# A change to a kernel

A Trainium2 kernel in raw Bass. Each change is traced through the code before it is run; then its result is given, and at the end why.

## The inputs

From the reference program:

~~~python
D_MODEL = 1024
BATCH = 1
SEQ = 1024
DEPTH = 1
DEC_BATCH = 1
DEC_SEQ = 64
PAST_LEN = 2048
CHUNK = 64
Q_BLOCK = 128
MIX_WIDTH = D_MODEL
DIFF_WIDTH = MIX_WIDTH // 2
SB_WIDTH = MIX_WIDTH - DIFF_WIDTH
DIFF_HEADS = 4
DIFF_QK_DIM = 64
DIFF_V_DIM = DIFF_WIDTH // DIFF_HEADS
DIFF_QK_WIDTH = DIFF_HEADS * 2 * DIFF_QK_DIM
SB_HEADS = 8
SB_HEAD_DIM = SB_WIDTH // SB_HEADS
IN_WIDTH = 2 * DIFF_QK_WIDTH + DIFF_WIDTH + 3 * SB_WIDTH
D_FF = -(-8 * D_MODEL // (3 * 256)) * 256
RMS_EPS = 1e-6
NEG_INF = -1e30
kernel_name = 'hymba_diff_stickbreak_stream_step'
_drawn_inputs = setup_inputs
def setup_inputs(seed: int = 0) -> dict:
    key = jax.random.key(seed)
    ks = jax.random.split(key, 20)
    f32 = jnp.float32
    nrm = lambda k, shape, scale: jax.random.normal(k, shape, f32) * scale
    return {
        'x_prompt': nrm(ks[0], (BATCH, SEQ, D_MODEL), 1.0),
        'x_sample': nrm(ks[1], (DEC_BATCH, DEC_SEQ, D_MODEL), 1.0),
        'cache_diff_k': nrm(ks[2], (DEPTH, DEC_BATCH, PAST_LEN, DIFF_HEADS, 2 * DIFF_QK_DIM), 1.0),
        'cache_diff_v': nrm(ks[3], (DEPTH, DEC_BATCH, PAST_LEN, DIFF_HEADS, DIFF_V_DIM), 1.0),
        'cache_sb_k': nrm(ks[4], (DEPTH, DEC_BATCH, PAST_LEN, SB_HEADS, SB_HEAD_DIM), 1.0),
        'cache_sb_v': nrm(ks[5], (DEPTH, DEC_BATCH, PAST_LEN, SB_HEADS, SB_HEAD_DIM), 1.0),
        'norm_attn_g': 1.0 + nrm(ks[6], (DEPTH, D_MODEL), 0.02),
        'w_in': nrm(ks[7], (DEPTH, D_MODEL, IN_WIDTH), D_MODEL ** -0.5),
        'lambda_q1': nrm(ks[8], (DEPTH, DIFF_QK_DIM), 0.1),
        'lambda_k1': nrm(ks[9], (DEPTH, DIFF_QK_DIM), 0.1),
        'lambda_q2': nrm(ks[10], (DEPTH, DIFF_QK_DIM), 0.1),
        'lambda_k2': nrm(ks[11], (DEPTH, DIFF_QK_DIM), 0.1),
        'diff_subln_g': 1.0 + nrm(ks[12], (DEPTH, DIFF_V_DIM), 0.02),
        'w_out': nrm(ks[13], (DEPTH, MIX_WIDTH, D_MODEL), MIX_WIDTH ** -0.5),
        'norm_ffn_g': 1.0 + nrm(ks[14], (DEPTH, D_MODEL), 0.02),
        'w_gate': nrm(ks[15], (DEPTH, D_MODEL, D_FF), D_MODEL ** -0.5),
        'w_up': nrm(ks[16], (DEPTH, D_MODEL, D_FF), D_MODEL ** -0.5),
        'w_down': nrm(ks[17], (DEPTH, D_FF, D_MODEL), D_FF ** -0.5),
        'norm_final_g': 1.0 + nrm(ks[18], (D_MODEL,), 0.02),
    }
def setup_inputs(seed=0):
    import zlib
    import numpy as np
    out = dict(_drawn_inputs(seed))
    spreads = {}
    factors = {'norm_attn_g': 2.734,
     'lambda_k1': 8.0,
     'lambda_q2': 8.0,
     'diff_subln_g': 6.046,
     'norm_ffn_g': 4.566,
     'norm_final_g': 8.402,
     'cache_diff_k': 8.0,
     'cache_diff_v': 8.0}
    for name, (base, spread) in spreads.items():
        noise = np.random.default_rng([zlib.crc32(name.encode()), seed]).standard_normal(out[name].shape)
        drawn = base * np.exp(spread * noise) if base else spread * noise
        out[name] = __import__('jax').numpy.asarray(drawn.astype(out[name].dtype))
    for name, factor in factors.items():
        out[name] = (out[name] * factor).astype(out[name].dtype)
    return out
~~~

## The kernel

This version passes the check below. Parts that the changes do not touch are left out, as marked.

~~~python
import itertools
import math
from contextlib import ExitStack
import concourse.bass as bass
from concourse import mybir
F32 = mybir.dt.float32
F32R = mybir.dt.float32r
ALU = mybir.AluOpType
ACT = mybir.ActivationFunctionType
AX = mybir.AxisListType
P = 128
CHUNK = 64
EPS = 1e-6
# ... lines 14 to 19 stand in the diff
    n = seq // P
    return [i for r in range(n // 2) for i in (r, n // 2 + r)] + [n]
# ... lines 22 to 24 left out
def norm_rows_act(nc, act, src, junk, sumsq, done, count):
    if count:
        act.wait_ge(done, count)
    nc.scalar.activation(junk, src, ACT.Square, accum_out=sumsq).then_inc(done, 1)
# ... lines 29 to 32 left out
def project(nc, t):
    dec, seq = t["dec"], t["seq"]
    tiles = token_tiles(seq, dec)
    NT = len(tiles)
    D = t["x_prompt"].shape[1]
    KD = D // P
    HK = KD // 2
    HT = seq // 2
    TT = HT // P
    order = list(range(TT)) + [NT - 1] + list(range(TT, NT - 1))
    rows = [tiles[i] for i in order]
    SAMPLE = TT
    NPROD = 7
    NG = t["w_in"].shape[1] // (2 * BANK)
    M = NPROD * NG
# ... lines 48 to 51 left out
    for _ in range(NG - 1):
        b11, b21, b12, b22, t2 = PLACES[-1]
        PLACES.append((b11, t2, b12, b21, b22))
    n_parts = [[("n", p, j) for j in range(2)] for p in range(TT + 1)]
    later = [(side, n) for n in range(4, M) for side in "ab"]
# ... lines 57 to 65 stand in the diff
    copy_order = [("p1", 0, r) for r in range(TT)]
    copy_order += [x for g in range(NG) for x in
                   ([("p1", g, r) for r in range(TT)] if g else []) + [("sample", 2 * g)] +
                   [("p5", g, r) for r in range(TT)] + [("sample", 2 * g + 1)]]
    high, low, sum_of, copy_of = ({what: n + 1 for n, what in enumerate(order_of)}
                                  for order_of in (high_order, low_order, sum_order, copy_order))
    with ExitStack() as ctx:
        def sbuf(name, shape, dtype=F32):
            return ctx.enter_context(nc.sbuf_tensor(name, shape, dtype))
        def psum(name, shape):
            return ctx.enter_context(nc.psum_tensor(name, shape, F32))
        def sem(name):
            return ctx.enter_context(nc.semaphore(name))
        a_raw = sbuf("a_raw", [P, 7, HK, HT])
# ... lines 80 to 86 left out
        s_out = t["s_out"]
# ... lines 88 to 95 left out
        ps_s = psum("ps_s", [P, 3, BANK])
# ... lines 97 to 99 left out
        g_loaded = sem("g_loaded")
# ... lines 101 to 103 left out
        turned = sem("turned")
        n_raw = sem("n_raw")
        highs_done = sem("highs_done")
        lows_done = sem("lows_done")
# ... lines 108 to 111 left out
        summed = sem("summed")
        steps_cleared = sem("steps_cleared")
        steps_loaded, steps_stored = t["steps_loaded"], t["steps_stored"]
        steps_made = sem("steps_made")
        stored = t["stored"]
# ... lines 117 to 122 stand in the diff
        def factors(n):
            g, q = divmod(n, NPROD)
            b11, b21, b12, b22, t2 = (w_raw[:, s] for s in PLACES[g])
            return ((a11, b11), (a12, b21), (s1, b11), (s2, t2), (s3, b12), (a22, b21), (s4, b22))[q]
        def landed(g, b):
# ... lines 128 to 137 left out
        def adds(n, r, last=True):
# ... lines 139 to 141 left out
        def wait_product(eng, n):
            eng.wait_ge(projected, done(n, TT - 1))
# ... lines 144 to 151 left out
        def _(sp):
# ... lines 153 to 175 left out
            for p in range(NT):
                if p:
                    load_x(p)
                if p == 0:
                    sp.dma_start(g_sb, t["norm_attn_g"].partition_broadcast(P)).then_inc(g_loaded, 16)
                for part in ((0,), (1, 2, 3))[p] if p < 2 else ():
                    k = slice(2 * (part % 2), 2 * (part % 2) + 2)
                    c = t["groups"][0] * BANK
                    sp.dma_start(w_raw[:, part // 2, k], w_in[:, 2 * part:2 * part + 2, c:c + BANK]) \
                        .then_inc(w_first_loaded[part], 16)
# ... lines 186 to 220 stand in the diff
                    load_w(g + 1, 1)
                    load_w(g + 1, 2)
                    load_w(g + 1, 3)
                if g == 0:
# ... lines 225 to 233 stand in the diff
        @block.gpsimd
        def _(pool):
            for p in range(NT):
                n = rows[p][1]
# ... lines 238 to 262 left out
        def _(act):
# ... lines 264 to 297 left out
            def store(g, upper, r):
                act.wait_ge(added, adds(NPROD * g + (5 if upper else 6), r))
                if g == TURNED:
                    dst = t["queries_T"][1 - upper][r * P:(r + 1) * P, upper * HT:(upper + 1) * HT]
                else:
                    dst = t["proj_out"][2 * g + 1 - upper][0][upper * HT + r * P:upper * HT + (r + 1) * P, :]
                act.dma_start(dst, out_sb[:, r]).then_inc(stored[r], 16)
# ... lines 305 to 309 left out
            def high_a(n, cols=slice(None)):
                wait_product(act, n - 2)
                nc.scalar.copy(slot(n)[0][:, :, cols], factors(n)[0][:, :, cols]).then_inc(highs_done, 1)
            def high_b(n):
# ... lines 314 to 317 left out
                else:
                    act.wait_ge(*landed(g, {0: 0, 1: 1, 6: 3}[q]))
                nc.scalar.copy(slot(n)[2], factors(n)[1]).then_inc(highs_done, 1)
# ... lines 321 to 326 stand in the diff
            turned_out(0)
            square(1)
# ... lines 329 to 360 left out
            for n in range(2, M):
                g, q = divmod(n, NPROD)
                for r in range(TT):
                    if q == 0:
                        copy_1(g, r)
# ... lines 366 to 372 stand in the diff
                if n + 2 < M:
                    if n + 2 in (4, 6):
# ... lines 375 to 381 left out
        def _(dve):
# ... lines 383 to 391 left out
            def low_n(p):
                t0, n = rows[p]
                for j in range(2):
                    dve.wait_ge(highs_done, high["n", p, j])
                    if p == SAMPLE:
                        hi, lo = (s_parts[:, j * HK:(j + 1) * HK, a:a + n] for a in (0, n))
                    else:
                        hi, lo = (x[:, :, t0:t0 + n] for x in slot(j)[0:2])
# ... lines 400 to 459 left out
            def add(n, r):
# ... lines 461 to 474 left out
                elif q == 4:
                    dve.wait_ge(added, adds(n - 1, r))
                    if g:
                        dve.wait_ge(stored[r], 32 * g)
# ... lines 479 to 484 left out
                else:
# ... lines 486 to 491 stand in the diff
            norm(0)
# ... lines 493 to 496 left out
            for k in (2, 3):
                nc.vector.tensor_copy(slot(0)[2][:, k], w_raw[:, 0, k]).then_inc(lows_done, 1)
            for k in (2, 3):
                dve.wait_ge(lows_done, low["own", k])
                _, _, hi, lo = slot(0)
# ... lines 502 to 543 left out
            low_sum(3, 3)
            sum_3()
# ... lines 546 to 554 stand in the diff
                    low_a(n + 2, ("a", n + 2))
                    low_b(n + 2)
# ... lines 557 to 563 left out
                if n == 8:
                    dve.wait_ge(g_loaded, 80)
                    for j in range(2):
                        nc.vector.tensor_tensor_reduce(lam_prod[:, j], lambdas[:, 2 * j], lambdas[:, 2 * j + 1], 1.0, 0.0,
                                                       ALU.mult, ALU.add, t["lam"][:, j:j + 1]).then_inc(t["lam_dve"], 1)
        @block.tensor
        def _(pe):
            def turn(p, j):
                n = rows[p][1]
                pe.wait_ge(normed, p + 1)
                if p:
                    pe.wait_ge(n_raw, 2 * (p - 1) + j + 1)
                out = ps_s[:, j].rearrange("p (k n) -> p k n", n=P)
# ... lines 577 to 582 stand in the diff
                cols = slice(r * P, (r + 1) * P)
                if n // NPROD == TURNED:
# ... lines 585 to 640 left out
            for n in range(2, M):
                g, q = divmod(n, NPROD)
                for r in range(TT):
                    if r == TT - 1 and q in (0, 1, 4, 6):
                        multiply_sample(n)
                    if n in (2, 3):
                        pe.wait_ge(lows_done, low[("s1", "s2")[n - 2], r])
                    if r == 0:
                        pe.wait_ge(lows_done, low["b", n])
                    res = free_bank(n, r)
                    for k in range(HK):
                        if n == 2 and r == 0 and k == 2:
                            turn(8, 0)
# ... lines 654 to 659 stand in the diff
    landed = t["m_loaded"][i % 2]
    sp.dma_start(t["md"][0:n, i % 2], t["mixed"][t0:t0 + n, 0:half]).then_inc(landed, 16)
    sp.dma_start(t["ms_raw"][:, i % 2, :, 0:n],
                 t["mixedT"].rearrange("(k p) n -> p k n", p=P)[:, :, t0:t0 + n]).then_inc(landed, 16)
    if t0 == t["seq"]:
        sp.dma_start(t["m1"], t["mixed1"][t0:t0 + n, :]).then_inc(landed, 16)
def norm_heads_dve(nc, dve, t, i):
    NT = t["seq"] // P + 1
# ... lines 668 to 695 left out
    NT = t["seq"] // P + 1
# ... lines 697 to 701 left out
def attend(nc, t):
    seq, dec, past = t["seq"], t["dec"], t["past"]
    NU, ND, SPU = 8, 4, 5
    NSTEP, SB0 = NU * SPU, ND * SPU
    LIVE = past + dec
    KW = seq + LIVE
    NB = seq // P
# ... lines 709 to 716 stand in the diff
    RAW, RING, ZS, AT, LAG, POS = 6, 4, 4, 4, 2, 5
    SCORE, EXP, JOIN = 3, 2, 1
    PP = 4 * P
# ... lines 720 to 726 stand in the diff
        return SPU - 1 if is_diff(x) else 2
    def is_sample(x):
        return x % SPU == sample_place(x)
    def is_diff(x):
        return x < SB0
    def parts(x):
# ... lines 733 to 736 left out
    def segments(n):
        ends = list(range(BANK, n, BANK)) + [n]
# ... lines 739 to 749 left out
    def groups(x):
        sizes = (4, 4, 3, 3, 3) if is_sample(x) else (3, 3, 3) if is_diff(x) else (4, 4, 4, 4, 2)
        ends = list(itertools.accumulate(sizes))
# ... lines 753 to 763 left out
    pieces = [("q", "new", 0, 0), ("k", "new", 0, 0), ("q", "new", PP, PP), ("k", "new", PP, PP),
              ("qk", "sample", 0, seq + past)]
    pieces += [("k", "cache", r, seq + r) for r in range(0, past, PP)]
    assert len(pieces) == PREPS
# ... lines 768 to 774 stand in the diff
    vpieces = [("new", r, PP, r // P) for r in range(0, seq, PP)]
    vpieces += [("cache", r, PP, NB + r // P) for r in range(0, past, PP)] + [("sample", 0, dec, VT - 1)]
    assert len(vpieces) == VPIECES
    KD = t["w_out"].shape[0] // P
    w_out = t["w_out"].rearrange("(k p) (j n) -> p k j n", p=P, n=BANK)
# ... lines 780 to 787 left out
        for s, slots in enumerate(SLICES):
# ... lines 789 to 796 left out
        for kind, table in (("prep", prep_at), ("shift", shift_at), ("wout", wout_at)):
# ... lines 798 to 803 left out
    def q_scale(u):
        return QSCALE / SLOPES[u] if u < ND else QSCALE
    def source(u, kind, where):
        side = "d" if u < ND else "s"
        return t[f"{where}_{side}{kind}"][:, (u % ND) * P:(u % ND + 1) * P]
# ... lines 809 to 817 stand in the diff
        if kind == "prep":
            return 2 if pieces[piece[1]][0] == "qk" else 1
# ... lines 820 to 824 left out
    for e, (kind, piece) in enumerate(raw_list):
        raw_landed.append((raw_landed[e - RAW] if e >= RAW else 0) + 16 * raw_loads(kind, piece))
    t["raw_final"] = {slot_of(e): raw_landed[e] for e in range(len(raw_list))}
    with ExitStack() as ctx:
        def sbuf(name, shape, dtype=F32):
            return ctx.enter_context(nc.sbuf_tensor(name, shape, dtype))
        def psum(name, shape):
# ... lines 832 to 849 stand in the diff
        lam = t["lam"]
        z_arena = sbuf("z", [P, ZS, SLOT])
# ... lines 852 to 864 left out
        raw_loaded = t["raw_loaded"]
# ... lines 866 to 872 left out
        zeroed = sem("zeroed")
# ... lines 874 to 881 left out
        prep_lo = sem("prep_lo")
# ... lines 883 to 901 left out
        def _(sp):
            def load_raw(e):
# ... lines 904 to 920 left out
                slot, landed = raw[:, slot_of(e)], raw_loaded[slot_of(e)]
# ... lines 922 to 924 left out
                elif kind == "prep":
                    u, j = piece
                    what, where, r, _ = pieces[j]
# ... lines 928 to 930 left out
                    elif what == "q":
                        src = t["queries_T"][u // ND][u % ND * P:(u % ND + 1) * P, r:r + PP]
                        sp.dma_start(slot.rearrange("p a b -> p (a b)"), src).then_inc(landed, 16)
                    else:
                        src = source(u, what, where)[r:r + PP, :].rearrange("(i p) n -> p i n", p=P)
                        sp.dma_start(slot, src).then_inc(landed, 16)
                else:
                    u, j = piece
                    where, r, rows, _ = vpieces[j]
                    src = source(u, "v", where)
                    if where == "sample":
# ... lines 942 to 948 stand in the diff
                            .then_inc(landed, 16)
                    else:
                        sp.dma_start(slot, src[r - 1:r + PP - 1, :].rearrange("(i p) n -> p i n", p=P)) \
                            .then_inc(landed, 16)
            def load_values(u):
                if u >= 2:
                    sp.wait_ge(a_used, grp0[SPU * (u - 1)])
                for j, (where, r, rows, place) in enumerate(vpieces):
                    landed = v_near[u % 2] if j < 2 else v_far[u % 2]
                    src = source(u, "v", where)[r:r + rows, :]
                    if u >= ND and where == "cache":
                        src = t["cache_steps"][r:r + rows, (u - ND) * P:(u - ND + 1) * P]
                    if rows >= P:
                        sp.dma_start(v[u % 2][:, place:place + rows // P],
                                     src.rearrange("(i p) n -> p i n", p=P)).then_inc(landed, 16)
                    else:
                        sp.dma_start(v[u % 2][0:rows, place], src).then_inc(landed, 16)
                if u >= ND:
                    if u >= ND + 2:
                        sp.wait_ge(o_done, SPU * (u - 1))
                    last = source(u, "v", "new").rearrange("(b p) n -> p n b", p=P)[P - 1]
                    sp.dma_start(v_last[u % 2][:, 0:NB], last, allow_slow_non_contiguous=True).then_inc(v_last_loaded[u % 2], 16)
                    sp.dma_start(v_last[u % 2][:, NB:NB + 1],
                                 source(u, "v", "sample")[dec - 1:dec, :].rearrange("r n -> n r"),
                                 allow_slow_non_contiguous=True) \
                        .then_inc(v_last_loaded[u % 2], 16)
            def store(x, only=None):
                u = x // SPU
                col = u * P
                sp.wait_ge(o_done, x + 1)
                o, landed = o_sb[:, x % 4], o_stored[x % 4]
                for r, (b, _, _) in enumerate(parts(x)):
                    if only is not None and r != only:
                        continue
                    tok = b * P
                    if is_sample(x) and is_diff(x):
                        sp.dma_start(t["mixed"][tok:tok + dec, col:col + P], o[0:dec, 0:P]).then_inc(landed, 16)
                        sp.dma_start(t["mixed1"][tok:tok + dec, col:col + P], o[dec:P, 0:P]).then_inc(landed, 16)
                    elif is_sample(x):
                        row = (u - ND) * P
                        for a in HALVES:
                            sp.dma_start(t["mixedT"][row + a:row + a + CHUNK, tok:tok + dec],
                                         o[a:a + CHUNK, 0:dec]).then_inc(landed, 16)
                    elif is_diff(x):
                        sp.dma_start(t["mixed"][tok:tok + P, col:col + P], o[:, r * P:(r + 1) * P]) \
                            .then_inc(landed, 16)
                    else:
                        row = (u - ND) * P
                        sp.dma_start(t["mixedT"][row:row + P, tok:tok + P], o[:, r * P:(r + 1) * P]) \
                            .then_inc(landed, 16)
            for slot in range(7):
                sp.wait_ge(t["stored"][slot], t["stored_qk"][slot])
# ... lines 1001 to 1003 left out
            for i in iterations:
# ... lines 1005 to 1011 stand in the diff
                if i == NSTEP - 3:
# ... lines 1013 to 1028 left out
        def _(pool):
            nc.gpsimd.memset(lowest[:], 0.0).then_inc(tables, 1)
            nc.gpsimd.iota(near[:], [[-1, seq]], base=seq - P, channel_multiplier=1,
                           allow_small_or_imprecise_dtypes=True).then_inc(tables, 1)
            for k, a in enumerate(HALVES):
# ... lines 1034 to 1039 stand in the diff
                nc.gpsimd.tensor_scalar(lowest[:, x % 4], lowest[:, x % 4], SLOPES[x // SPU], 0.0, ALU.mult,
                                        ALU.add).then_inc(lowest_scaled, 1)
# ... lines 1042 to 1058 left out
                scale_lowest(x)
            make_masks()
# ... lines 1061 to 1067 stand in the diff
                if u >= 2 and j == 0:
                    act.wait_ge(scored, seg0[SPU * (u - 1)])
                if what == "q":
                    e = raw_of["prep", piece]
                    act.wait_ge(raw_loaded[slot_of(e)], raw_landed[e])
                    src = raw[:, slot_of(e)].rearrange("p a b -> p (a b)")
                else:
                    act.wait_ge(prep_turned, turned_count(piece))
                    src = ps_z[:, bank_of["prep", piece] % RING]
                if what == "k":
                    nc.scalar.copy(kT_hi[u % 2][:, place:place + PP], src).then_inc(prep_hi, 1)
                elif what == "q":
                    nc.scalar.activation(qT_hi[u % 2][:, place:place + PP], src, ACT.Copy,
                                         scale=q_scale(u)).then_inc(prep_hi, 1)
# ... lines 1082 to 1086 left out
            def exps(x, j):
# ... lines 1088 to 1090 left out
                if is_sample(x):
                    r, h, n, at, low = 0, 0, LIVE, 0, len(units(x)) - 1
                else:
                    r, h = divmod(j, 2)
                    _, off, n = parts(x)[r]
# ... lines 1096 to 1175 left out
        def _(dve):
            def prepare(piece):
                u, j = piece
                what, _, _, place = pieces[j]
                dve.wait_ge(prep_hi, prep_count(piece))
                if what == "q":
                    src = raw[:, slot_of(raw_of["prep", piece])].rearrange("p a b -> p (a b)")
                else:
                    src = ps_z[:, bank_of["prep", piece] % RING]
                if what == "k":
                    nc.vector.tensor_tensor(kT_lo[u % 2][:, place:place + PP], src,
# ... lines 1187 to 1195 stand in the diff
                        nc.vector.scalar_tensor_tensor(qS_lo[u % 2][part], src[a:a + CHUNK, 0:dec], q_scale(u),
                                                       qS_hi[u % 2][part].bitcast(F32), ALU.mult, ALU.subtract)
                    nc.vector.tensor_tensor(kT_lo[u % 2][:, place:place + dec], src[:, P:P + dec],
                                            kT_hi[u % 2][:, place:place + dec].bitcast(F32),
                                            ALU.subtract).then_inc(prep_lo, 1)
# ... lines 1201 to 1210 left out
            def read_scores(x, j):
                r, a, m, c = units(x)[j]
                b, off, n = parts(x)[r]
# ... lines 1214 to 1294 left out
                nc.vector.tensor_copy(t["wo_hi"][k][:, j * BANK:(j + 1) * BANK],
                                      raw[:, slot_of(e)].rearrange("p a b -> p (a b)")).then_inc(wo_hi_done, 1)
            def low_w_out(n):
# ... lines 1298 to 1300 left out
                nc.vector.tensor_tensor(t["wo_lo"][k][part], raw[:, slot_of(raw_of["wout", n])].rearrange("p a b -> p (a b)"),
                                        t["wo_hi"][k][part].bitcast(F32), ALU.subtract).then_inc(wo_lo_done, 1)
            def negative_lambda():
# ... lines 1304 to 1306 left out
                nc.vector.tensor_scalar(lam[:, 5:6], lam[:, 4:5], -LAM_INIT, None, ALU.add).then_inc(lam_dve, 1)
                dve.wait_ge(lam_dve, 4)
# ... lines 1309 to 1320 stand in the diff
                    dve.wait_ge(lam_dve, 5)
                if i == 0:
# ... lines 1323 to 1344 left out
        def _(pe):
            def release(e):
                if e < RING:
                    return
                kind, what = bank_list[e - RING]
# ... lines 1350 to 1358 left out
            def prepare(piece):
                u, j = piece
                what = pieces[j][0]
# ... lines 1362 to 1369 left out
                for k in range(n):
                    last = nc.tensor.transpose(ps[:, k * P:k * P + m], raw[0:m, slot_of(e), k], t["ident"][0:m, 0:m])
                last.then_inc(prep_turned, 1)
            def score(x, j):
                u = x // SPU
# ... lines 1375 to 1384 stand in the diff
                if is_sample(x):
                    release(e)
                    out = ps_z[:, e % RING, 0:m]
                    k_hi, k_lo = kT_hi[u % 2][:, seq + a:seq + a + m], kT_lo[u % 2][:, seq + a:seq + a + m]
                    nc.tensor.matmul(out, qS_hi[u % 2], k_hi, start=True, stop=False)
                    nc.tensor.matmul(out, qS_hi[u % 2], k_lo, start=False, stop=False)
                    nc.tensor.matmul(out, qS_lo[u % 2], k_hi, start=False, stop=True).then_inc(scored, 1)
                    return
                release(e)
                release(e + 1)
# ... lines 1395 to 1400 stand in the diff
                for h in range(2):
                    nc.tensor.matmul(outs[h], q_hi[h], k_lo[h], start=False, stop=False)
                for h in range(2):
                    nc.tensor.matmul(outs[h], q_lo[h], k_hi[h], start=False, stop=True).then_inc(scored, 1)
# ... lines 1405 to 1418 left out
                    last = nc.tensor.transpose(ps_aT[0:m, G % 2, k], z(x, at, m), t["ident"][:, :])
# ... lines 1420 to 1477 left out
    tiles = [token_tiles(t["seq"], t["dec"])[i] for i in mix_order(t["seq"])]
    NT = len(tiles)
    D = t["x_prompt"].shape[1]
    KD = D // P
    HK = KD // 2
    wo_hi, wo_lo = t["wo_hi"], t["wo_lo"]
    lam = t["lam"]
    with ExitStack() as ctx:
        def sbuf(name, shape, dtype=F32):
            return ctx.enter_context(nc.sbuf_tensor(name, shape, dtype))
# ... lines 1488 to 1510 left out
        g_loaded = sem("g_loaded3")
        combined = t["combined"]
        turned = sem("turned3")
# ... lines 1514 to 1527 left out
        ends = [(k + 1) * P - (TH - t["seq"] // 2) for k in range(NT // 2)]
# ... lines 1529 to 1717 left out
                        last = nc.tensor.transpose(ps_n[:, j, k, 0:n], xn[0:n, c:c + P], t["ident"][0:n, 0:n])
# ... lines 1719 to 1759 left out
    HK = x.shape[1] // 2
    return x[:, 0:HK, 0:P], x[:, HK:, 0:P], x[:, 0:HK, P:], x[:, HK:, P:]
def w_sum_dve(nc, dve, t, k):
    a11, _, a21, a22 = first_blocks(t)
# ... lines 1764 to 1780 left out
    HK, CW = w_hi.shape[1], t["half"] // 2
# ... lines 1782 to 1791 left out
    seq, dec = t["seq"], t["dec"]
    tiles = token_tiles(seq, dec)
    NT, T = len(tiles), seq + dec
    D = t["x_prompt"].shape[1]
    KD = D // P
    HK = KD // 2
# ... lines 1798 to 1802 left out
    NU = NF
    NPROD = 7
    M = NPROD * NU
# ... lines 1806 to 1809 left out
    TT = HT // P
    GROUPS = [range(k, min(k + 4, NP)) for k in range(0, NP, 4)]
    NG = len(GROUPS)
# ... lines 1813 to 1828 left out
        def sbuf(name, shape, dtype=F32):
            return ctx.enter_context(nc.sbuf_tensor(name, shape, dtype))
# ... lines 1831 to 1834 left out
        staging, shared, blocks, raw_n, spare = t["staging"], t["shared"], t["blocks"], t["raw_n"], t["spare"]
# ... lines 1836 to 1915 left out
        raw_loaded = t["raw_loaded"][0:RAWS]
# ... lines 1917 to 1932 left out
        g_loaded = sem("g_loaded4")
# ... lines 1934 to 2449 left out
def encoder_step(nc, t):
    D = t["x_prompt"].shape[1]
    tiles = token_tiles(t["seq"], t["dec"])
    T = t["seq"] + t["dec"]
    with (
        nc.sbuf_tensor("ident", [P, P], F32) as ident,
        nc.sbuf_tensor("neg_half", [P, 4], F32) as neg_half,
        nc.sbuf_tensor("lam", [P, 8], F32) as lam,
        nc.semaphore("lam_dve") as lam_dve,
        nc.sbuf_tensor("staging", [P, 3 * D], F32) as staging,
        nc.sbuf_tensor("shared", [P, 2 * D * D // P], F32R) as shared,
        nc.semaphore("m_loaded0") as m_loaded0,
        nc.semaphore("m_loaded1") as m_loaded1,
        nc.semaphore("pair_loaded0") as pair_loaded0,
        nc.semaphore("pair_loaded1") as pair_loaded1,
        nc.semaphore("parts_split_hi") as n_hi,
        nc.semaphore("parts_split_lo") as n_lo,
        nc.semaphore("part_sums") as sums,
        nc.sbuf_tensor("subln", [P, P], F32) as subln,
        nc.sbuf_tensor("head_stats", [P, 3, 2, t["mixed1"].shape[1] // P], F32) as head_stats,
        ExitStack() as ctx,
    ):
        stored = [ctx.enter_context(nc.semaphore(f"stored{i}")) for i in range(7)]
        raw_loaded = [ctx.enter_context(nc.semaphore(f"raw_loaded{i}")) for i in range(6)]
        o_stored = [ctx.enter_context(nc.semaphore(f"o_stored{i}")) for i in range(4)]
        t.update(lam_dve=lam_dve)
        t.update(ident=ident, neg_half=neg_half, lam=lam, staging=staging, shared=shared)
# ... lines 2477 to 2501 left out
        t["stored_all"] = [96] * 4 + [48] * 2 + [96]
        t["groups"] = [1, 2, 0, 3, 4, 5]
        t["proj_out"] = [t["proj_out"][i] for i in t["groups"]]
        t["cache_steps"] = nc.dram_tensor("cache_steps", (t["past"], half), F32, kind="Internal").ap()
# ... lines 2506 to 2514 stand in the diff
            @block.sync
            def _(sp):
                sp.dma_start(staging[:, 0:D], t["x_prompt"][0:P, :]).then_inc(t["x_first_loaded"], 16)
            @block.gpsimd
            def _(pool):
                nc.gpsimd.memset(ident[:], 0.0).then_inc(cleared, 1)
                nc.gpsimd.memset(neg_half[:], -0.5).then_inc(cleared, 1)
                pool.wait_ge(cleared, 2)
# ... lines 2523 to 2530 stand in the diff
        WIDTH = HK * TH
        with (
            nc.sbuf_tensor("blocks", [P, 5 * WIDTH], F32) as blocks,
            nc.sbuf_tensor("parts_early", [P, 6 * WIDTH], F32R) as parts_early,
            nc.psum_tensor("ps_feed", [P, 4, 2, BANK], F32) as ps,
        ):
# ... lines 2537 to 2550 left out
            at = 6 * WIDTH + 2 * HK * P
# ... lines 2552 to 2566 left out
    seq, dec, past, D = xp.shape[1], xs.shape[1], ck.shape[2], xp.shape[2]
# ... lines 2568 to 2581 left out
        rows = seq if "prompt" in name else dec
        shape = out_shapes.get(name, (rows, half))
# ... lines 2584 to 2591 left out
        for kind in "kv":
# ... lines 2593 to 2609 left out
~~~

## The check

Each version is built for the chip and then run in the instruction-level simulator with its race detector on. The run must end, and the outputs must be finite and agree with the reference within bounds. A version can fail by a data race, a semaphore race, a deadlock, NaN or inf, wrong values, a read of memory that it has not written, or a refusal by the build. The simulator fills memory that was never written with NaN and refuses most reads of bytes that still belong to an earlier tile.

## Change 1, to the kernel above

~~~diff
--- before.py
+++ after.py
@@ -14,6 +14,8 @@
 NEG_INF = -1e30
 LAM_INIT = 0.8 - 0.6 * math.exp(-0.3 * 0)
 BANK = 512
+QSCALE = -(64 ** -0.5)
+SLOPES = [2.0 ** (-8.0 / 4 * (u + 1)) for u in range(4)]
 def token_tiles(seq, dec):
     return [(i * P, P) for i in range(seq // P)] + [(seq, dec)]
 def mix_order(seq):
@@ -57,9 +59,10 @@
     first_parts = [("s1", 0), ("b", 2)] + [("s1", r) for r in range(1, TT)]
     first_parts += [("s2", 0), ("b", 3)] + [("s2", r) for r in range(1, TT)]
     high_order = [("w", 0), ("w", 1)] + n_parts[0] + [("w", k) for k in range(HK, KD)]
-    high_order += sum(n_parts[1:], []) + ["both"] + first_parts + later
+    first_unit = [("q", 0), ("q", 1), ("k", 0), ("k", 1)]
+    high_order += sum(n_parts[1:], []) + ["both"] + first_parts + later + first_unit
     low_order = [("w", 0), ("w", 1)] + n_parts[0] + [("own", 2), ("own", 3)] + [("w", k) for k in range(2, KD)]
-    low_order += sum(n_parts[1:], []) + ["both"] + first_parts + later
+    low_order += sum(n_parts[1:], []) + ["both"] + first_parts + later + first_unit
     sum_order = ["both", ("t1", 0), ("s1", 0), ("s1", 1), ("s1", 2), ("t2", 0), ("s1", 3)]
     sum_order += [("s2", r) for r in range(TT)] + ["s3", ("t3", 0), ("t4", 0), "s4"]
     sum_order += [(kind, g) for g in range(1, NG) for kind in ("t1", "t2", "t3", "t4")]
@@ -117,6 +120,13 @@
         early = s_raw[:].rearrange("p a k n -> p (a k n)")[:, 0:6 * CHUNK].rearrange("p (j n) -> p j n", n=CHUNK)
         lambdas, lam_prod = early[:, 0:4], early[:, 4:6]
         block = ctx.enter_context(nc.Block())
+        def first_raw(what):
+            kind, j = what
+            return a_raw[:, 2 * j + (kind == "k"), 0]
+        def first_half(parts, what):
+            kind, j = what
+            return t["even_" + kind][parts][:, j * BANK:(j + 1) * BANK]
+        first_scale = QSCALE / SLOPES[0]
         def slot(n):
             x = t["shared"][:, n % 2 * 4 * HK * BANK:(n % 2 + 1) * 4 * HK * BANK]
             return [x[:, j * HK * BANK:(j + 1) * HK * BANK].rearrange("p (k n) -> p k n", k=HK) for j in range(4)]
@@ -186,35 +196,33 @@
                 if p == 4:
                     load_w(0, 2)
                     load_w(0, 3)
-            def load_first_qk():
-                for s in range(7):
-                    sp.wait_ge(stored[s], t["stored_qk"][s])
-                sp.wait_ge(steps_stored, 16 * (t["cache_sv"].shape[0] // P))
-                q_place, k_place = t["raw_order"][0:2]
-                sp.dma_start(t["staging"][:, q_place * BANK:(q_place + 1) * BANK],
-                             t["queries_T"][0][0:P, 0:4 * P]).then_inc(t["raw_loaded"][q_place], 16)
-                sp.dma_start(t["staging"][:, k_place * BANK:(k_place + 1) * BANK].rearrange("p (i n) -> p i n", n=P),
-                             t["new_dk"][0:4 * P, 0:P].rearrange("(i p) n -> p i n", p=P)) \
-                    .then_inc(t["raw_loaded"][k_place], 16)
-            def load_more_qk():
-                places = t["raw_order"][2:5]
-                slots = [t["staging"][:, s * BANK:(s + 1) * BANK] for s in places]
-                landed = [t["raw_loaded"][s] for s in places]
-                sp.wait_ge(stored[places[0]], t["stored_all"][places[0]])
-                sp.dma_start(slots[0], t["queries_T"][0][0:P, 4 * P:8 * P]).then_inc(landed[0], 16)
-                sp.wait_ge(stored[places[1]], t["stored_all"][places[1]])
-                sp.dma_start(slots[1].rearrange("p (i n) -> p i n", n=P),
-                             t["new_dk"][4 * P:8 * P, 0:P].rearrange("(i p) n -> p i n", p=P)).then_inc(landed[1], 16)
-                sp.wait_ge(stored[places[2]], t["stored_all"][places[2]])
-                for j, kind in enumerate("qk"):
-                    sp.dma_start(slots[2][0:dec, j * P:(j + 1) * P],
-                                 t[f"sample_d{kind}"][:, 0:P]).then_inc(landed[2], 16)
+            def load_first_unit():
+                sp.wait_ge(lows_done, low["a", M - 1])
+                for j in range(2):
+                    rows_of = slice(j * BANK, (j + 1) * BANK)
+                    sp.dma_start(first_raw(("q", j)), t["queries_T"][0][0:P, rows_of]).then_inc(g_loaded, 16)
+                    sp.dma_start(first_raw(("k", j)).rearrange("p (i n) -> p i n", n=P),
+                                 t["new_dk"][rows_of, 0:P].rearrange("(i p) n -> p i n", p=P)).then_inc(g_loaded, 16)
+            def load_sample_and_cache(e):
+                place = t["raw_order"][e]
+                x, landed = t["staging"][:, place * BANK:(place + 1) * BANK], t["raw_loaded"][place]
+                if e == 0:
+                    for j, kind in enumerate("qk"):
+                        sp.dma_start(x[0:dec, j * P:(j + 1) * P], t[f"sample_d{kind}"][:, 0:P]).then_inc(landed, 16)
+                else:
+                    r = (e - 1) * BANK
+                    sp.dma_start(x.rearrange("p (i n) -> p i n", n=P),
+                                 t["cache_dk"][r:r + BANK, 0:P].rearrange("(i p) n -> p i n", p=P)).then_inc(landed, 16)
             for g in range(NG):
                 more = g + 1 < NG
-                if not more:
-                    load_first_qk()
                 if more:
                     load_w(g + 1, 0)
+                else:
+                    for place in range(7):
+                        sp.wait_ge(stored[place], t["stored_qk"][place])
+                    sp.wait_ge(steps_stored, 16 * (t["cache_sv"].shape[0] // P))
+                    for e in range(2):
+                        load_sample_and_cache(e)
                 store_half(c11, NPROD * g + 1, 0, 0, 4)
                 store_sample(2 * g)
                 if more:
@@ -225,9 +233,13 @@
                     sp.wait_ge(lows_done, low["both"])
                     for j, name in enumerate(("lambda_q1", "lambda_k1", "lambda_q2", "lambda_k2")):
                         sp.dma_start(lambdas[:, j], t[name].partition_broadcast(P)).then_inc(g_loaded, 16)
+                if not more:
+                    load_first_unit()
                 store_half(c12, NPROD * g + 4, 1, 1, 5)
                 if not more:
-                    load_more_qk()
+                    for e in range(2, 5):
+                        sp.wait_ge(stored[t["raw_order"][e]], t["stored_all"][t["raw_order"][e]])
+                        load_sample_and_cache(e)
                 store_sample(2 * g + 1)
             for s in (4, 5):
                 sp.wait_ge(stored[s], t["stored_all"][s])
@@ -321,6 +333,14 @@
             def high_sum(n, r):
                 act.wait_ge(sums_made, sum_of[("s1", "s2")[n - 2], r])
                 high_a(n, slice(r * P, (r + 1) * P))
+            def high_unit(what):
+                kind, j = what
+                if kind == "q":
+                    nc.scalar.activation(first_half(0, what), first_raw(what), ACT.Copy,
+                                         scale=first_scale).then_inc(highs_done, 1)
+                else:
+                    act.wait_ge(turned, 2 * NT + j + 1)
+                    nc.scalar.copy(first_half(0, what), ps_s[:, 2 * j]).then_inc(highs_done, 1)
             square(0)
             high_first(0)
             high_first(1)
@@ -366,7 +386,14 @@
                     if q == 2:
                         copy_5(g, r)
                 if n == M - 1:
-                    for r in range(TT - 1):
+                    nc.scalar.preload_act_table_set("natural_log_exp_and_others")
+                    act.wait_ge(g_loaded, 80 + 64)
+                    wait_product(act, M - 2)
+                    for what in first_unit[0:3]:
+                        high_unit(what)
+                    store(g, 0, 0)
+                    high_unit(first_unit[3])
+                    for r in range(1, TT - 1):
                         store(g, 0, r)
                 if n > 2 and q in (1, 6):
                     copy_sample(2 * g + q // 6)
@@ -486,6 +513,20 @@
                     dve.wait_ge(added, adds(NPROD * g + 3, r))
                     dve.wait_ge(stored[r], 32 * g + 16)
                     nc.vector.tensor_tensor(out_sb[:, r], ps, c22[:, r], ALU.add).then_inc(added, 1)
+            def low_unit(what):
+                kind, j = what
+                dve.wait_ge(highs_done, high[what])
+                hi, lo = first_half(0, what).bitcast(F32), first_half(1, what)
+                if kind == "q":
+                    x = first_raw(what)
+                    if j:
+                        nc.vector.scalar_tensor_tensor(t["even_last"][:], x[:, BANK - P:], first_scale,
+                                                       hi[:, BANK - P:], ALU.mult, ALU.subtract)
+                        x, hi = x[:, 0:BANK - P], hi[:, 0:BANK - P]
+                    nc.vector.scalar_tensor_tensor(lo, x, first_scale, hi, ALU.mult,
+                                                   ALU.subtract).then_inc(lows_done, 1)
+                else:
+                    nc.vector.tensor_tensor(lo, ps_s[:, 2 * j], hi, ALU.subtract).then_inc(lows_done, 1)
             def add_low_rows(m):
                 dve.wait_ge(copied, copy_of["sample", m])
                 nc.vector.tensor_tensor(s_out[:], sample_bank(m)[dec:2 * dec], s_out[:], ALU.add).then_inc(summed, 1)
@@ -546,9 +587,14 @@
             sum_t(0, 3)
             for n in range(2, M):
                 g, q = divmod(n, NPROD)
+                if n == M - 1:
+                    low_unit(first_unit[0])
+                    low_unit(first_unit[1])
                 if q not in (0, 2):
                     for r in range(TT):
                         add(n, r)
+                        if n == M - 1 and r < 2:
+                            low_unit(first_unit[2 + r])
                 if n > 2 and q in (1, 6):
                     add_low_rows(2 * g + q // 6)
                 if n + 2 < M:
@@ -577,6 +623,14 @@
                 for k in range(HK):
                     c = (HK * j + k) * P
                     last = nc.tensor.transpose(out[:, k, 0:n], xn[0:n, p % 2, c:c + P], t["ident"][0:n, 0:n])
+                last.then_inc(turned, 1)
+            def turn_unit(j):
+                pe.wait_ge(g_loaded, 80 + 64)
+                if j:
+                    pe.wait_ge(summed, 2 * (NG - 1) + 1)
+                for k in range(HK):
+                    last = nc.tensor.transpose(ps_s[:, 2 * j, k * P:(k + 1) * P],
+                                               first_raw(("k", j))[:, k * P:(k + 1) * P], t["ident"][:, :])
                 last.then_inc(turned, 1)
             def passes(n, r, k, res, start):
                 a_hi, a_lo, b_hi, b_lo = slot(n)
@@ -654,6 +708,8 @@
                             turn(8, 1)
                         last = passes(n, r, k, res, k == 0)
                     last.then_inc(projected, 1)
+                    if n == M - 1 and r < 2:
+                        turn_unit(r)
 def load_mixed(t, sp, i):
     t0, n = token_tiles(t["seq"], t["dec"])[mix_order(t["seq"])[i]]
     half = t["mixed1"].shape[1]
@@ -709,8 +765,6 @@
     HALF = (NB + 1) * P
     SLOT = 2 * HALF
     VT = NB + -(-LIVE // P)
-    QSCALE = -(64 ** -0.5)
-    SLOPES = [2.0 ** (-8.0 / ND * (u + 1)) for u in range(ND)]
     MASKED = 1e30
     WIDE = 256
     READY = 5
@@ -720,7 +774,7 @@
     PREPS, VPIECES = 9, 7
     SHIFTED = (0, 1, VPIECES - 1)
     EARLY = t["w_out"].shape[0] // P
-    FIRST = -6
+    FIRST, MADE = -3, 4
     HALVES = (0, CHUNK)
     SLICES = ((0, 1), (2, 3), (4,))
     def sample_place(x):
@@ -768,7 +822,9 @@
     prep_at, shift_at, wout_at = {}, {}, {}
     for u in range(NU):
         for j in range(PREPS):
-            prep_at.setdefault(SPU * u - 6 + j // 2, []).append((u, j))
+            if u or j >= MADE:
+                at = FIRST + (j - MADE) // 2 if not u else -1 + (j + 1) // 2 if u == 1 else SPU * u - 6 + j // 2
+                prep_at.setdefault(at, []).append((u, j))
         if u >= ND:
             for j, i in zip(SHIFTED, (-2, -1, 0)):
                 shift_at.setdefault(SPU * u + i, []).append((u, j))
@@ -809,9 +865,9 @@
     def slot_of(e):
         return t["raw_order"][e % RAW]
     def prep_count(piece):
-        return PREPS * piece[0] + piece[1] + 1
+        return PREPS * piece[0] + piece[1] + 1 - MADE
     def turned_count(piece):
-        return (PREPS - 2) * piece[0] + sum(what != "q" for what, _, _, _ in pieces[:piece[1] + 1])
+        return (PREPS - 2) * piece[0] + sum(what != "q" for what, _, _, _ in pieces[:piece[1] + 1]) - MADE // 2
     def shift_count(piece):
         return len(SHIFTED) * (piece[0] - ND) + SHIFTED.index(piece[1]) + 1
     def raw_loads(kind, piece):
@@ -832,18 +888,10 @@
             return ctx.enter_context(nc.psum_tensor(name, shape, F32))
         def sem(name):
             return ctx.enter_context(nc.semaphore(name))
-        taken = [0]
-        def share(n):
-            a = taken[0]
-            taken[0] += n
-            return t["shared"][:, a:a + n]
-        kT_hi = [share(KW), sbuf("kT_hi", [P, KW], F32R)[:]]
-        kT_lo = [share(KW), sbuf("kT_lo", [P, KW], F32R)[:]]
-        qT_hi = [share(seq), sbuf("qT_hi", [P, seq], F32R)[:]]
-        qT_lo = [sbuf(f"qT_lo{b}", [P, seq], F32R)[:] for b in range(2)]
+        kT_hi, kT_lo = ([t["even_k"][a], sbuf(name, [P, KW], F32R)[:]] for a, name in enumerate(("kT_hi", "kT_lo")))
+        qT_hi, qT_lo = ([t["even_q"][a], sbuf(name, [P, seq], F32R)[:]] for a, name in enumerate(("qT_hi", "qT_lo")))
         qS_hi = [sbuf(f"qS_hi{b}", [P, P], F32R)[:] for b in range(2)]
         qS_lo = [sbuf(f"qS_lo{b}", [P, P], F32R)[:] for b in range(2)]
-        assert taken[0] <= t["wo_early"]
         v = [sbuf(f"v{b}", [P, VT, P])[:] for b in range(2)]
         v_last = [sbuf(f"v_last{b}", [P, NB + 1])[:] for b in range(2)]
         raw = t["staging"][:].rearrange("p (s i n) -> p s i n", s=RAW, n=P)
@@ -942,7 +990,7 @@
                         sp.dma_start(slot[0:1, 0], source(u, "v", "cache")[past - 1:past, :]).then_inc(landed, 16)
                         sp.dma_start(slot[1:dec, 0], src[0:dec - 1, :]).then_inc(landed, 16)
                     elif r == 0:
-                        sp.wait_ge(zeroed, 1)
+                        sp.wait_ge(zeroed, 10)
                         sp.dma_start(slot[0:1, 0], zero_row[0:1, :]).then_inc(landed, 16)
                         sp.dma_start(slot[1:P, 0], src[0:P - 1, :]).then_inc(landed, 16)
                         sp.dma_start(slot[:, 1:4], src[P - 1:PP - 1, :].rearrange("(i p) n -> p i n", p=P)) \
@@ -1005,7 +1053,9 @@
                 while loaded < len(raw_list) and loaded <= raw_last[i] + RAW - 1:
                     load_raw(loaded)
                     loaded += 1
-                if i % SPU == 1 and 0 <= (i + 4) // SPU < NU:
+                if i == FIRST:
+                    load_values(0)
+                if i % SPU == 1 and 0 < i and (i + 4) // SPU < NU:
                     load_values((i + 4) // SPU)
                 if 0 <= i - 2:
                     store(i - 2)
@@ -1034,6 +1084,10 @@
                 pool.wait_ge(tables, k + 2)
                 nc.gpsimd.iota(far[a:a + CHUNK], [[-1, LIVE]], base=past, channel_multiplier=1,
                                allow_small_or_imprecise_dtypes=True).then_inc(tables, 1)
+            for q in qS_hi + qS_lo:
+                for a in HALVES:
+                    off = q[a:a + CHUNK, CHUNK - a:P - a].bitcast(mybir.dt.uint32)
+                    nc.gpsimd.memset(off, 0).then_inc(zeroed, 1)
             def scale_lowest(x):
                 pool.wait_ge(tables, 4)
                 pool.wait_ge(biased, seg0[x + 1])
@@ -1061,7 +1115,6 @@
             norm_heads_pool(nc, pool, t, 0)
         @block.scalar
         def _(act):
-            nc.scalar.preload_act_table_set("natural_log_exp_and_others")
             def prepare(piece):
                 u, j = piece
                 what, _, _, place = pieces[j]
@@ -1187,9 +1240,12 @@
                                             kT_hi[u % 2][:, place:place + PP].bitcast(F32),
                                             ALU.subtract).then_inc(prep_lo, 1)
                 elif what == "q":
-                    nc.vector.scalar_tensor_tensor(qT_lo[u % 2][:, place:place + PP], src, q_scale(u),
-                                                   qT_hi[u % 2][:, place:place + PP].bitcast(F32), ALU.mult,
-                                                   ALU.subtract).then_inc(prep_lo, 1)
+                    hi, lo = qT_hi[u % 2][:, place:place + PP].bitcast(F32), qT_lo[u % 2][:, place:place + PP]
+                    if u % 2 == 0 and place:
+                        nc.vector.scalar_tensor_tensor(t["even_last"][:], src[:, PP - P:], q_scale(u), hi[:, PP - P:],
+                                                       ALU.mult, ALU.subtract)
+                        src, hi = src[:, 0:PP - P], hi[:, 0:PP - P]
+                    nc.vector.scalar_tensor_tensor(lo, src, q_scale(u), hi, ALU.mult, ALU.subtract).then_inc(prep_lo, 1)
                 else:
                     for a in HALVES:
                         part = (slice(a, a + CHUNK), slice(a, a + CHUNK))
@@ -1309,12 +1365,8 @@
                 nc.vector.tensor_copy(lam_rows[CHUNK:], lam[CHUNK:, 5:6]).then_inc(lam_dve, 1)
             nc.vector.memset(zero_row[:], 0.0).then_inc(zeroed, 1)
             nc.vector.memset(lam_rows[0:CHUNK], 1.0).then_inc(zeroed, 1)
-            for q in qS_hi + qS_lo:
-                for a in HALVES:
-                    off = q[a:a + CHUNK, CHUNK - a:P - a].bitcast(mybir.dt.uint32)
-                    nc.vector.memset(off, 0).then_inc(zeroed, 1)
             for i in iterations:
-                if i == FIRST + 1:
+                if i == FIRST:
                     near_distances()
                 if i == -1:
                     negative_lambda()
@@ -1375,10 +1427,10 @@
                 r, a, m, c = units(x)[j]
                 b = parts(x)[r][0]
                 e = bank_of["score", (x, j)]
-                if j == 0 and x % SPU == 0:
-                    pe.wait_ge(prep_lo, PREPS * u + 4)
+                if j == 0 and x % SPU == 0 and u:
+                    pe.wait_ge(prep_lo, prep_count((u, 3)))
                 if j == 0 and is_sample(x):
-                    pe.wait_ge(prep_lo, PREPS * (u + 1))
+                    pe.wait_ge(prep_lo, prep_count((u, PREPS - 1)))
                     if u < 2:
                         pe.wait_ge(zeroed, 10)
                 m = max(m, WIDE)
@@ -1395,6 +1447,8 @@
                 rows = [slice(h, h + CHUNK) for h in HALVES]
                 outs = [ps_z[:, (e + h) % RING, 0:m] for h in range(2)]
                 q_hi, q_lo = ([q[u % 2][p, b * P:(b + 1) * P] for p in rows] for q in (qT_hi, qT_lo))
+                if u % 2 == 0 and b == NB - 1:
+                    q_lo = [t["even_last"][p] for p in rows]
                 k_hi, k_lo = ([k[u % 2][p, a:a + m] for p in rows] for k in (kT_hi, kT_lo))
                 for h in range(2):
                     nc.tensor.matmul(outs[h], q_hi[h], k_hi[h], start=True, stop=False)
@@ -2506,9 +2560,14 @@
         t["queries_T"] = [nc.dram_tensor(f"queries_T{i}", (half, t["seq"]), F32, kind="Internal").ap()
                           for i in range(2)]
         t["raw_order"] = [4, 5, 0, 1, 2, 3]
-        t["wo_early"] = D * D // P
-        t["wo_hi"], t["wo_lo"] = ([shared[:, a + (k % (D // P // 2)) * D + (t["wo_early"] if k < D // P // 2 else 0):][:, 0:D]
+        upper = D * D // P
+        t["wo_hi"], t["wo_lo"] = ([shared[:, a + (k % (D // P // 2)) * D + (0 if k < D // P // 2 else upper):][:, 0:D]
                                    for k in range(D // P)] for a in (0, D * D // P // 2))
+        KW = t["seq"] + t["past"] + t["dec"]
+        ends = list(itertools.accumulate((upper, KW, KW, t["seq"], t["seq"] - P)))
+        assert ends[-1] <= shared.shape[1]
+        t["even_k"] = [shared[:, a:a + KW] for a in ends[0:2]]
+        t["even_q"] = [shared[:, a:b] for a, b in zip(ends[2:4], ends[3:5])]
         cleared = ctx.enter_context(nc.semaphore("cleared"))
         t["x_first_loaded"] = ctx.enter_context(nc.semaphore("x_first_loaded"))
         with nc.Block() as block:
@@ -2523,8 +2582,9 @@
                 nc.gpsimd.affine_select(out=ident[:], in_=ident[:], compare_op=ALU.not_equal, fill=1.0, base=0,
                                         pattern=[[-1, P]], channel_multiplier=1).then_inc(cleared, 1)
                 pool.wait_ge(cleared, 3)
-        with nc.sbuf_tensor("s_out", [t["dec"], BANK], F32) as s_out:
-            t["s_out"] = s_out
+        with nc.sbuf_tensor("s_out", [t["dec"], BANK], F32) as s_out, \
+                nc.sbuf_tensor("even_last", [P, P], F32R) as even_last:
+            t["s_out"], t["even_last"] = s_out, even_last
             project(nc, t)
             attend(nc, t)
         TH, HK = T // 2, D // P // 2
~~~

### Trace

1. The hunks in order.
   - `QSCALE` and `SLOPES` move to module level.
   - Four `first_unit` entries join `high_order` and `low_order`.
   - Helpers `first_raw` (in `a_raw`) and `first_half` (in `even_q`/`even_k`).
   - SP: `load_first_unit` and `load_sample_and_cache` replace the two old loaders (`g_loaded`, `raw_loaded`).
   - ACT: `high_unit`, a table preload, reordered stores.
   - DVE: `low_unit`, with `even_last`.
   - PE: `turn_unit` into `ps_s` banks 0 and 2 (`turned`).
   - attend: `FIRST` -6 to -3, `MADE` 4, new `prep_at`, counts, shared q/k buffers, `zeroed` memsets moved to GpSimd, `load_values(0)` moved, `even_last` in `score`.
   - encoder: the halves of `wo_hi`/`wo_lo` swap; `even_*` regions appear.

2. Constants. `8.0 / 4` equals the old `8.0 / ND` with ND=4. IN_WIDTH=3072, so NG=3, M=21, M-1=20, HK=4, TT=4, NT=9.

3. Regions of `shared`, which has 16384 columns. `upper`=8192 and KW=3136, so `ends` = 8192, 11328, 14464, 15488, 16384. The assertion holds exactly. `slot(n)` takes 8192 columns, so slot(1) is 8192 to 16383 and product 20 sits in slot(0). Can the early unit overwrite operands in use? Product 19 uses slot(1). ACT has `wait_product(act, M - 2)` before any `high_unit`, and DVE waits `highs_done`. Product 19 has q=5, outside the sample set (0,1,4,6). Product 20 reads only columns below 8192.

4. `even_q[1]` is 896 wide. For q with j=1, `first_half(1, what)` slices 512:1024 of it. With clipping that leaves 384, matching `x[:, 0:BANK - P]`. attend's `qT_lo[...][:, place:place + PP]` at 512 depends on the same clipping. Does the builder clip? Access-pattern indexing is described as NumPy-like, which clips; no printed line shows an earlier use past the end. It stays a small risk.

5. Who still needs `a_raw` when SP overwrites blocks 0..3? SP waits `low["a", M - 1]`. `low_a(20)` follows ACT's high copy, and both are the last entries reading an `a` factor; what follows is ("b",20), from `w_raw`. The destination is [P,512], since HT=512.

6. Sources in DRAM. `queries_T` and `new_dk` come from earlier groups. On the last g, SP waits `stored_qk` for all seven places before `store_half(c11...)`, hence before `load_first_unit`, the same values the old loader used. The sample rows were also covered by those values.

7. `g_loaded`: 16 + 64 = 80 before, then four DMAs make 144. DVE waits 80 at n=8; the new DMAs follow `low["a",20]`, which DVE makes at n=18. No new increment can fill that wait. ACT and PE wait only for the full 144, so sharing one semaphore among four DMAs is safe.

8. PSUM. `turn_unit(0)` writes `ps_s[:, 0]`; `turn_unit(1)` writes `ps_s[:, 2]` after `summed` ≥ 5, that is, sample m=4 added. Sample m=5 is open from q=4 to q=6. Which bank does it hold? `sample_bank` is left out. The wait is consistent with even m in bank 2 and odd m in bank 1; nothing printed contradicts it. ACT reads bank 0 after `turned` ≥ 19 (2*9+1), and DVE reads it after `high["k",0]`, so the readers are serial.

9. Hang hunt at n=20.
   - ACT does q0, q1, k0, store(0), k1, store(1), store(2).
   - DVE does low q0, low q1, add(20,0), low k0, add(20,1), low k1, add(20,2), add(20,3).
   - PE does product (20,0), turn 0, (20,1), turn 1, (20,2), the sample, (20,3).
   - ACT k0 needs only PE turn 0. Store(0) needs add(20,0), which needs highs q0 and q1, already done. Low k0 needs high k0, ahead of store(0). High k1 needs turn 1, whose `summed` 5 came at n=15.
   - SP's wait on `low["a",20]` precedes only the c12 store and later ones, and no printed DVE step before n=18 needs those.
   - No cycle appears. The sequences match `high_order` and `low_order`.

10. ACT table preload. Only Copy follows in the project, and the Trainium skill's "ScalarE: Activation LUTs" says cheap functions such as copy are in every set. attend's exp/ln set then remains loaded.

11. Raw list. Unit 0 leaves (0,4),(0,5) at -3, (0,6),(0,7) at -2, (0,8) at -1. Unit 1: j=0 at -1, j=1,2 at 0, j=3,4 at 1, up to 8 at 3. Unit 2 runs from 4 to 8. So raw e=0 is the sample (two DMAs, 32 on place 4), e=1..4 are cache rows 0, 512, 1024, 1536, exactly what `load_sample_and_cache` loads into places 4,5,0,1,2. Places 0..2 wait `stored_all`. The starting `loaded` is left out, but five preloads existed before too.

12. Counts. `prep_count((0,4))`=1 and ((1,0))=6, after unit 0's five. `turned_count((0,4))`=3-2=1, ((1,1))=7+1-2=6, after five. Sample u=0 waits 5. Unit 1's first score waits `prep_count((1,3))`=9. Unit 0's first score needs no wait, because its writers are in the preceding block.

13. `even_last`. Written by DVE without an increment, with the later op on the same queue carrying it. Does the later increment cover the first write? The PSUM page of the Trainium skill calls the VectorE queue strict FIFO, and the writes drain in turn; the split pass for `qS_lo` has the same shape. Rewrite for u=2: ACT waits `scored` ≥ seg0[5], all of unit 0, before its high, and DVE follows `prep_hi`. The reader takes it only for u even and b=7, columns 896:1024, which is what was stored.

14. `zeroed`: DVE gives 2 and GpSimd 8. Counts below 10 are now ambiguous; the printed waits, SP and PE, both use 10. The memsets cover only off-diagonal blocks, disjoint from the sample's diagonal ones, in SBUF and as uint32. A hidden lower wait cannot be judged.

15. `load_values(0)` formerly came at i=-4, now at FIRST; i=1 gives unit 1. Its predecessor, `load_raw(6)`, waits for a slot freed by unit 0's first preps, independent of values. `near_distances` moves to FIRST and its iota runs early on GpSimd, right after the memset of `lowest`.

16. W_out halves: chunks k<4 now use 0..8191, free in attend; k≥4 overlap unit 6's buffers as before, now including `qT_lo`. All of these are read by the same score matmuls, so one wait on their completion covers the addition.

17. Weighing. No certain fault emerged. The riskiest new access is ACT and DVE writing `even_k`/`even_q` over slot(1) while products run, closed by `wait_product(act, M - 2)`. What remains is the clipped slice (build refusal), the unseen bank of sample m=5, and a possible hidden `zeroed` wait. The forecast is a pass.

Verdict before the run: it passes the check (chance of passing: 75 in 100).

### Result

The version was refused by the build.

~~~text
IndexError: slice (Some(512), Some(1024), None) for dimension 1 is out of range [0, 896] for [128, 896]
  line 408, in project: @block.vector
  line 592, in _: low_unit(first_unit[1])
  line 519, in low_unit: hi, lo = first_half(0, what).bitcast(F32), first_half(1, what)
  line 128, in first_half: return t["even_" + kind][parts][:, j * BANK:(j + 1) * BANK]
~~~

## Trying a fix

Step 4 found it: `first_half` asks for 512:1024 of the 896 columns of `even_q[1]`, and the builder refuses instead of clipping. Exact ends are needed there and in `prepare`; `score` likewise slices 896:1024 before `even_last` replaces it. Widening would break `assert ends[-1] <= shared.shape[1]`.

~~~diff
--- before.py
+++ after.py
@@ -126,5 +126,6 @@
         def first_half(parts, what):
             kind, j = what
-            return t["even_" + kind][parts][:, j * BANK:(j + 1) * BANK]
+            x = t["even_" + kind][parts]
+            return x[:, j * BANK:min((j + 1) * BANK, x.shape[1])]
         first_scale = QSCALE / SLOPES[0]
         def slot(n):
@@ -1241,9 +1242,10 @@
                                             ALU.subtract).then_inc(prep_lo, 1)
                 elif what == "q":
-                    hi, lo = qT_hi[u % 2][:, place:place + PP].bitcast(F32), qT_lo[u % 2][:, place:place + PP]
+                    hi = qT_hi[u % 2][:, place:place + PP].bitcast(F32)
                     if u % 2 == 0 and place:
                         nc.vector.scalar_tensor_tensor(t["even_last"][:], src[:, PP - P:], q_scale(u), hi[:, PP - P:],
                                                        ALU.mult, ALU.subtract)
                         src, hi = src[:, 0:PP - P], hi[:, 0:PP - P]
+                    lo = qT_lo[u % 2][:, place:place + src.shape[1]]
                     nc.vector.scalar_tensor_tensor(lo, src, q_scale(u), hi, ALU.mult, ALU.subtract).then_inc(prep_lo, 1)
                 else:
@@ -1447,7 +1449,9 @@
                 rows = [slice(h, h + CHUNK) for h in HALVES]
                 outs = [ps_z[:, (e + h) % RING, 0:m] for h in range(2)]
-                q_hi, q_lo = ([q[u % 2][p, b * P:(b + 1) * P] for p in rows] for q in (qT_hi, qT_lo))
+                q_hi = [qT_hi[u % 2][p, b * P:(b + 1) * P] for p in rows]
                 if u % 2 == 0 and b == NB - 1:
                     q_lo = [t["even_last"][p] for p in rows]
+                else:
+                    q_lo = [qT_lo[u % 2][p, b * P:(b + 1) * P] for p in rows]
                 k_hi, k_lo = ([k[u % 2][p, a:a + m] for p in rows] for k in (kT_hi, kT_lo))
                 for h in range(2):
~~~

The second low half becomes 512:896, so destination, source and high part all have 384 columns, in both blocks. Block 7 of an even unit reads only `even_last`, and odd units keep all 1024 columns. Instructions, counts and space stay the same. The remaining risk is an ordering fault in the change that the refusal hid, above all the bank of the open sample product or a left-out wait on `zeroed`; a pass is more likely. Chance of passing: 77 in 100.

The patched version failed with a data race.

~~~text
RaceCondition: Serialization hazard (Pool instruction with Q7 core 0 writing SBUF partitions 64-79 then Pool instruction with Q7 core 4 writing SBUF partitions 64-79): the earlier instruction is Pool instruction #104 and engine Pool is only synchronized with Pool instructions through #96 when the current instruction issues; two Q7 cores both reading, or both writing, the same 16 SBUF partitions at the same time can corrupt data and hang the Pool engine (seen on trn2 hardware). Make the Pool engine wait for the earlier instruction's completion before it issues the current one.
Earlier instruction:
I-3015 :  PL Memset out=[dt.uint32@qS_lo1_set+8192:[[128, 64], [1, 64]]] mode=Const constant=0  update:S[zeroed]++1
Current instruction:
[cut]
~~~

### A second try, on top of the first

The build now passes: the slice fault is gone, and a Pool race that it hid shows. Change 1 moved eight `qS` memsets from DVE to GpSimd. The last, #104 on `qS_lo1`, starts at partition 64, so Q7 core 0 writes partitions 64-79. The current instruction is cut; its core 4 on 64-79 implies an operand starting at partition 0, likely in `scale_lowest` or `make_masks`. `pool.wait_ge(tables, 4)` covers the last `far` iota, which would be #96, but none of the eight `qS` memsets. Within the loop, cores 0-3 serve both halves, so no partition group changes core. A repair must order all eight before the next full-height instruction. Since DVE adds two to `zeroed`, 8 would be ambiguous; 10 after the loop covers every left-out caller.

~~~diff
--- before.py
+++ after.py
@@ -1090,4 +1090,5 @@
                     off = q[a:a + CHUNK, CHUNK - a:P - a].bitcast(mybir.dt.uint32)
                     nc.gpsimd.memset(off, 0).then_inc(zeroed, 1)
+            pool.wait_ge(zeroed, 10)
             def scale_lowest(x):
                 pool.wait_ge(tables, 4)
~~~

The count 10 is eight memsets plus the two DVE memsets of `zero_row` and `lam_rows`, so the wait covers completion of #104 and all before it. Those DVE memsets come before the iteration loop and carry no printed wait on Pool, so no cycle is visible. The existing waits on 10 stay valid. What remains is a further hazard in project or attend that this message preceded, such as a left-out wait or a PSUM bank; passing is still likelier. Chance of passing: 76 in 100.

The patched version passed the check.

The run shows the check passing with both repairs; no run tested a hunk alone, and the patched version was not run on a chip. The wait cures the race and keeps the memsets on GpSimd. "order all eight" asks too much: the four lower-half memsets keep their cores. GpSimd gives up overlap with them and two DVE memsets. "reads only `even_last`" holds for the low part; `q_hi` still reads `qT_hi`. The message's current instruction is cut and the body of `make_masks` is left out, so naming `scale_lowest` or `make_masks` was a guess.

## Why change 1 failed

The builder raises `IndexError` for a slice past the extent and does not clip it as NumPy does. That rule comes from the message. Before the change each `qT_lo` was a full `[P, seq]` tensor, and `first_half` did not exist.

The second fault rests on another rule. A Pool compute instruction counts its Q7 cores from the start partition of its operand. Two instructions that start at different partitions can therefore give the same 16 partitions to different cores. The Trainium skill's "GPSIMD Engine Reference" says that consecutive Pool instructions are not a barrier between cores. The message extends this to two cores that both read or both write the same 16 partitions, and asks the later instruction to wait for the earlier one's completion. With `nc.vector.memset`, the old code put no Q7 core on the `qS` blocks.

On a chip. The build refuses this version, so no program exists and nothing reaches a chip.

The trace in hindsight. Step 4 found the exact slice, then let it pass by reading "NumPy-like" indexing as clipping. No printed line showed a slice past the end being accepted. The helper produced `lo` at full width while the caller trimmed `x` and `hi` by hand to `BANK - P`, so the hunk depended on an unproved convention.

Step 13 missed the third place: the line that builds `q_hi, q_lo` is evaluated before the `even_last` line, so its slice at the last block counts even though the result is discarded.

Step 14 checked the printed waits and the blocks that the memsets cover, but not whether GpSimd should itself wait for them. The second run showed that it must. The move to another engine called for a comparison of start partitions with the neighbouring Pool instructions: the memsets with `a` = 64 against those that start at partition 0. `pool.wait_ge(tables, 4)` counts another semaphore, which none of the eight `qS` memsets increments.

Step 17 called the writes to `even_k`/`even_q` the riskiest access, and its list of what remains leaves out the Pool race.

To carry over. When a change shortens a buffer, evaluate every slice of it at the last index against the new width, including slices whose result is replaced afterwards; an end past the extent is refused by this builder, not clipped. When a change moves instructions to GpSimd, compare their start partitions with those of the Pool instructions around them, and add a wait or an explicit drain where two different cores would both read, or both write, the same 16 partitions and nothing orders the two yet.
